# A change to a kernel

A Trainium2 kernel in raw Bass. Each change is traced through the code before it is run; then its result is given, and at the end why.

## The inputs

From the reference program:

~~~python
D_MODEL = 1024
BATCH = 1
SEQ = 512
DEPTH = 1
HEAD_DIM = 128
DN_HEADS = D_MODEL // 256
DN_WIDTH = DN_HEADS * HEAD_DIM
CONV_WIDTH = 4
CHUNK = 64
SWA_GROUPS = ((128, 1), (512, 4), (2048, 16))
N_GROUPS = 3
SWA_HEADS = D_MODEL // 256
SWA_WIDTH = SWA_HEADS * HEAD_DIM
ROPE_DIM = HEAD_DIM // 4
ROPE_THETA = 500000.0
N_BRANCHES = 2
EPS = 1e-6
NEG_INF = -1e30
IN_SIZES = (3 * DN_WIDTH, DN_WIDTH, DN_HEADS, DN_HEADS,
            N_GROUPS * SWA_WIDTH, N_GROUPS * SWA_WIDTH, N_GROUPS * SWA_WIDTH, SWA_WIDTH,
            N_BRANCHES * D_MODEL)
IN_COLS = sum(IN_SIZES)
DEPTH_2 = 2
N_MEM = 256
GRID_W = 64
Q_BLOCK = 128
NEG_INF_2 = -1e30
D_FF = 2816
MLA_HEADS = 8
MLA_Q_LORA = 256
MLA_KV_LORA = 128
MLA_NOPE = 64
MLA_ROPE = 32
MLA_QK = MLA_NOPE + MLA_ROPE
MLA_V = 64
ROPE_THETA_2 = 10000.0
SWA_HEADS_2 = 4
SWA_KV_HEADS = 2
SWA_GROUP = SWA_HEADS_2 // SWA_KV_HEADS
SWA_DH = 64
SWA_WINDOW = 128
NA_HEADS = 4
NA_DH = 64
NA_KR = 8
NA_KC = 16
MEM_HEADS = 4
def setup_inputs(seed=0):
    out = dict(first_inputs(seed))
    for name, value in second_inputs(seed + 1).items():
        if name != "x":
            out[name + "_2"] = value
    return out
def setup_inputs(seed=0):
    import zlib
    import numpy as np
    out = dict(_drawn_inputs(seed))
    spreads = {}
    factors = {'norm_w': 3.901,
     'dn_dt_bias': 8.0,
     'dn_norm_w': 5.719,
     'q_norm_w': 8.0,
     'k_norm_w': 8.0,
     'ffn1_norm_2': 4.515,
     'mla_q_norm_2': 6.844,
     'mla_kv_norm_2': 3.129,
     'mla_q_gain_2': 6.515,
     'mla_k_gain_2': 6.236,
     'swa_q_gain_2': 8.0,
     'swa_k_gain_2': 8.0,
     'swa_sink_2': 6.525,
     'na_q_gain_2': 8.0,
     'na_k_gain_2': 8.0,
     'mem_norm_x_2': 8.0,
     'mem_norm_m_2': 8.0,
     'mem_q_gain_2': 8.0,
     'mem_k_gain_2': 8.0,
     'ffn2_norm_2': 7.004}
    for name, (base, spread) in spreads.items():
        noise = np.random.default_rng([zlib.crc32(name.encode()), seed]).standard_normal(out[name].shape)
        drawn = base * np.exp(spread * noise) if base else spread * noise
        out[name] = __import__('jax').numpy.asarray(drawn.astype(out[name].dtype))
    for name, factor in factors.items():
        out[name] = (out[name] * factor).astype(out[name].dtype)
    return out
~~~

## The kernel

This version passes the check below. Parts that the changes do not touch are left out, as marked.

~~~python
import itertools
from contextlib import ExitStack, contextmanager
import numpy as np
import concourse.bass as bass
from concourse import mybir
F32 = mybir.dt.float32
F32R = mybir.dt.float32r
ALU = mybir.AluOpType
ACT = mybir.ActivationFunctionType
AX = mybir.AxisListType
P = 128
T = 512
TT = T // P
D = 1024
KT = D // P
# ... lines 16 to 18 left out
RING = 4
SLOT = 11 * P
HD = 128
# ... lines 22 to 25 left out
NG = 3
ROPE1 = HD // 4
LAYERS = 2
NMEM = 256
D_FF = 2816
FT = D_FF // P
GRID_W = 64
MLA_HEADS, NOPE, ROPE2, MLA_V = 8, 64, 32, 64
QK2 = NOPE + ROPE2
DH = 64
# ... lines 36 to 38 left out
class Tally:
    def __init__(self, credit):
        self.credit, self.count, self.turn, self.per = credit, {}, None, {}
# ... lines 42 to 47 left out
    def ready(self, s, k=1):
        self.count.setdefault((s.name, "ready"), self.credit.get(s.name, 0))
        return self._next((s.name, "ready"), k)
    def passed(self, s, value):
        self.count[(s.name, "ready")] = value
    def free(self, s, k=1):
        return self._next((s.name, "free"), k)
    @contextmanager
    def loop(self, engine, n, ready=(), free=()):
# ... lines 57 to 59 left out
        before = {k: self.count.get(k, 0) for k in per}
# ... lines 61 to 67 left out
class Scope:
    def __init__(self, nc, ctx, part, credit):
        self.nc, self.ctx, self.part, self.credit, self.sems = nc, ctx, part, credit, {}
    def sb(self, name, *shape, dtype=F32, ctx=None):
        ctx = self.ctx if ctx is None else ctx
        return ctx.enter_context(self.nc.sbuf_tensor(f"{self.part}_{name}", [P, *shape], dtype))
    def sem(self, name, credit=0):
        s = self.ctx.enter_context(self.nc.semaphore(f"{self.part}_{name}"))
        self.sems[name] = s
        if credit:
            self.credit[s.name] = credit
        return s
def psum_banks(nc, ctx):
    return [ctx.enter_context(nc.psum_tensor(f"bank{i}", [P, 512], F32)) for i in range(8)]
# ... lines 82 to 88 left out
class Shared:
    def __init__(self, nc, sc, banks, xT, ones, own_h=True, slot=SLOT):
        self.nc, self.banks, self.xT, self.ones = nc, banks, xT, ones
        with ExitStack() as loads:
            self.ring = sc.sb("weight_ring", RING, slot, ctx=loads)
        self.ring_lo = sc.sb("weight_ring_low", RING, slot, dtype=F32R)
        if own_h:
            self.h_hi = sc.sb("h_hi", KT, T, dtype=F32R)
        self.sq = sc.sb("squares", 2, T)
        self.rstd = sc.sb("rstd", T)
        self.w_full = [sc.sem(f"w_full{i}") for i in range(RING)]
        self.strip_done = sc.sem("strip_done", RING)
        if not own_h:
            self.sq_sum = sc.sb("squares_sum", T)
            self.tile_sq = sc.sb("tile_squares", 2, T)
        self.sq_step = sc.sem("sq_step")
        self.sq_summed = sc.sem("sq_summed")
        self.norm_mm = sc.sem("norm_mm")
        self.squared = sc.sem("squared")
        self.sum_mm = sc.sem("sum_mm", 2)
        self.ln_done = sc.sem("ln_done")
        self.rstd_done = sc.sem("rstd_done")
        self.h_done = sc.sem("h_done")
        self.x_done = sc.sem("x_done", 2)
        self.act_done = sc.sem("act_done", 2)
        self.silu_done = sc.sem("silu_done")
# ... lines 115 to 117 left out
    width = src.shape[-1]
# ... lines 119 to 124 left out
def norm_pool(e, seen, sh, src, width=T, wait_x=True, first=False, also=None):
# ... lines 126 to 128 left out
    for k in range(KT):
# ... lines 130 to 137 left out
        sq = sh.tile_sq[:, k % 2, 0:width]
# ... lines 139 to 143 left out
def norm_pe(e, seen, sh, width=T):
# ... lines 145 to 147 left out
def norm_at_once_act(e, seen, sh, x_load):
    for k in range(KT):
        e.wait_ge(x_load[k], 16)
        e.wait_ge(sh.sum_mm, seen.free(sh.sum_mm))
        e.activation(sh.sq[:, k % 2, :], sh.xT[:, k, :], ACT.Square).then_inc(sh.squared, 1)
    e.wait_ge(sh.sum_mm, seen.ready(sh.sum_mm, KT))
    rstd_act(e, seen, sh, T, sh.rstd)
def norm_at_once_pe(e, seen, sh):
    for k in range(KT):
        e.wait_ge(sh.squared, seen.ready(sh.squared))
        e.matmul(sh.banks[7][:, :], sh.ones[:, :], sh.sq[:, k % 2, :], start=(k == 0),
                 stop=(k == KT - 1)).then_inc(sh.sum_mm, 1)
def norm_act(e, seen, sh, width=T, rstd=None):
    e.wait_ge(sh.norm_mm, seen.ready(sh.norm_mm))
    rstd_act(e, seen, sh, width, sh.rstd if rstd is None else rstd)
def rstd_act(e, seen, sh, width, rstd):
# ... lines 164 to 166 left out
    e.activation(rstd[:, 0:width], rstd[:, 0:width], ACT.Exp, scale=-0.5).then_inc(sh.rstd_done, 1)
def norm_dve(e, seen, sh, src, out, gain, done, width=T, tiles=KT):
    e.wait_ge(sh.rstd_done, seen.ready(sh.rstd_done))
    for k in range(tiles):
        e.scalar_tensor_tensor(out=out[:, k, 0:width], in0=src[:, k, 0:width], scalar=gain[:, k:k + 1],
                               in1=sh.rstd[:, 0:width], op0=ALU.mult, op1=ALU.mult).then_inc(done, 1)
# ... lines 173 to 193 left out
def resid_dve(e, seen, sh, parts, factor):
    tiles = RING // parts
    with seen.loop(e, KT // tiles, ready=[(sh.strip_done, RING)]) as it:
# ... lines 197 to 199 left out
            e.scalar_tensor_tensor(out=x, in0=sh.banks[4 + j % 2][:, :], scalar=factor, in1=x,
                                   op0=ALU.mult, op1=ALU.add).then_inc(sh.x_done, 1)
# ... lines 202 to 207 stand in the diff
        self.h_hi, self.h_lo = sc.sb("h_hi", KT, T, dtype=F32R), sc.sb("h_lo", KT, T, dtype=F32R)
        self.a_hi, self.a_lo = ffn("act_hi", FT), ffn("act_lo", FT)
        self.w_hi_done = sc.sem("w_hi_done")
        self.w_lo_done = sc.sem("w_lo_done")
        self.g_scaled = sc.sem("gate_scaled")
        self.u_scaled = sc.sem("up_scaled")
        self.h_hi_done = sc.sem("h_hi_done")
        self.h_full = sc.sem("h_full_done")
        self.a_ready = sc.sem("act_ready")
        self.a_hi_done = sc.sem("act_hi_done")
    def high(self, at):
        return self.w_hi[:, at % 2, :]
    def low(self, at):
        return self.w_lo[:, at % RING, :]
class Halves1:
    def __init__(self, sc, w_lo):
        self.w_hi, self.w_lo = sc.sb("w_hi", 2, KT * P, dtype=F32R), w_lo
        self.elsewhere = {}
        self.w_hi_done = sc.sem("w_hi_done")
        self.w_lo_done = sc.sem("w_lo_done")
    def high(self, at):
        return self.elsewhere.get(at, self.w_hi[:, at % 2, :])
    def low(self, at):
        return self.w_lo[:, at % RING, :]
def split_strip_act(e, seen, sh, hv, at, width):
    e.wait_ge(sh.w_full[at % RING], seen.ready(sh.w_full[at % RING], 16))
    e.copy(hv.high(at)[:, 0:width], sh.ring[:, at % RING, 0:width]).then_inc(hv.w_hi_done, 1)
def split_strip_dve(e, seen, sh, hv, at, width):
    e.wait_ge(hv.w_hi_done, seen.ready(hv.w_hi_done))
    e.tensor_tensor(hv.low(at)[:, 0:width], sh.ring[:, at % RING, 0:width],
                    hv.high(at)[:, 0:width].bitcast(F32), ALU.subtract).then_inc(hv.w_lo_done, 1)
# ... lines 239 to 245 left out
def halves_here(e, seen, sh, hv, at, mixed=False):
# ... lines 247 to 258 left out
def ffn_pe(e, seen, sh, hv, at, more_norm=None):
# ... lines 260 to 302 left out
def h_high_act(e, sh, gain, done, hi, k, x_written=None):
# ... lines 304 to 306 left out
def h_low_dve(e, seen, sh, hv, gain, k, hi=None, lo=None):
# ... lines 308 to 312 left out
def ffn_act(e, seen, sh, hv, at, next_width=None, next_gain=None, x_before=2, norm=None, next_square=None):
# ... lines 314 to 320 left out
    def tile(f, j, width, split=True):
# ... lines 322 to 331 left out
    tile(0, 0, W_IN, split=False)
# ... lines 333 to 356 left out
def ffn_dve(e, seen, sh, hv, at, next_width=None, next_gain=None, norm=None, residual=None):
# ... lines 358 to 363 left out
    def tile(f, j, width, split=True):
# ... lines 365 to 377 left out
        e.tensor_tensor(hv.tmp[:, j, :], hv.up[:, :], hv.tmp[:, j, :], ALU.mult).then_inc(hv.a_ready, 1)
        e.wait_ge(hv.a_hi_done, seen.ready(hv.a_hi_done))
        e.tensor_tensor(hv.a_lo[:, f, :], hv.tmp[:, j, :], hv.a_hi[:, f, :].bitcast(F32),
                        ALU.subtract).then_inc(sh.act_done, 1)
    tile(0, 0, W_IN, split=False)
# ... lines 383 to 392 left out
    for n in range(KT):
        width = W_OUT if n < KT - 1 else next_width
        if width is not None:
            split_strip_dve(e, seen, sh, hv, at + 2 * n + 2, width)
        if next_gain is not None and n > 0:
# ... lines 398 to 402 left out
        if width is not None:
            split_strip_dve(e, seen, sh, hv, at + 2 * n + 3, width)
# ... lines 405 to 417 stand in the diff
        self.rstd = sc.sem("job_rstd_done", len(sum_banks))
        self.roped = sc.sem("job_roped")
        self.done = sc.sem("job_done", 2)
def jobs_pe_steps(e, seen, sh, jb, at, jobs, hv=None, mixed=False, early=(), sum_banks=None):
    banks = sh.banks
    sum_banks = jb.sum_banks if sum_banks is None else sum_banks
    fewer = len(jb.sum_banks) - len(sum_banks)
    for j in range(len(jobs) + 1):
        for turn in (("finish", "begin") if j in early else ("begin", "finish")):
            if turn == "begin" and j < len(jobs):
                job = jobs[j]
                r0, rn = job["rows"]
# ... lines 430 to 432 left out
                for i, part in enumerate(job["parts"]):
                    if job.get("halves"):
                        at = halves_here(e, seen, sh, hv, at, mixed)
                        for m, (off, (hi, lo)) in enumerate(part):
                            mm = halves_mm(e, banks[j % 2][:, 0:job["width"]], hv, at - 1, off // P, hi, lo,
# ... lines 438 to 442 left out
                    for m, (off, rhs) in enumerate(part):
                        mm = e.matmul(banks[j % 2][r0:r0 + rn, 0:job["width"]], w[:, off:off + rn], rhs,
                                      start=(i == 0 and m == 0),
                                      stop=(i == len(job["parts"]) - 1 and m == len(part) - 1))
                    mm.then_inc(sh.strip_done, 1)
            if turn == "finish" and j > 0:
# ... lines 449 to 457 stand in the diff
    for _ in jobs_pe_steps(e, seen, sh, jb, at, jobs, hv, mixed):
        pass
    return at + sum(len(job["parts"]) for job in jobs)
def jobs_act_steps(e, seen, sh, jb, jobs, hv=None, at=0, early=(), sum_banks=None):
    sum_banks = jb.sum_banks if sum_banks is None else sum_banks
    for j in range(len(jobs) + 1):
        for turn in (("finish", "begin") if j in early else ("begin", "finish")):
            if turn == "begin" and j < len(jobs):
                job = jobs[j]
                r0, rn = job["rows"]
                w = job["width"]
                e.wait_ge(sh.strip_done, seen.ready(sh.strip_done, len(job["parts"])))
                e.wait_ge(jb.summed, seen.free(jb.summed))
                src = sh.banks[j % 2][r0:r0 + rn, 0:w]
                if "by" in job:
# ... lines 473 to 485 stand in the diff
                e.activation(jb.rs[:, b, 0:w], jb.rs[:, b, 0:w], ACT.Exp, scale=-0.5).then_inc(jb.rstd, 1)
        yield
def jobs_act(e, seen, sh, jb, jobs, hv=None, at=0):
    for _ in jobs_act_steps(e, seen, sh, jb, jobs, hv, at):
        pass
def jobs_dve_steps(e, seen, sh, jb, jobs, hv=None, at=0, count_strips=False, early=()):
    for j in range(len(jobs) + 1):
        for turn in (("finish", "begin") if j in early else ("begin", "finish")):
            if turn == "begin" and j < len(jobs):
                job = jobs[j]
                r0, rn = job["rows"]
                w = job["width"]
                for zeros, sem in job.get("zeros", ()):
                    e.memset(zeros, 0.0).then_inc(sem, 1)
                own, bank = jb.g[r0:r0 + rn, j % 2, 0:w], sh.banks[j % 2][r0:r0 + rn, 0:w]
                strips = seen.ready(sh.strip_done, len(job["parts"])) if count_strips else None
                squared = seen.ready(jb.squared)
                e.wait_ge(jb.done, seen.free(jb.done))
                if "by" in job:
                    e.wait_ge(sh.strip_done, strips)
                    if job.get("grid"):
                        e.tensor_tensor(grid_tiles(own), grid_rows(bank), grid_rows(job["by"][r0:r0 + rn, 0:w]),
                                        ALU.mult).then_inc(jb.gained, 1)
                    else:
                        e.tensor_tensor(own, bank, job["by"][r0:r0 + rn, 0:w], ALU.mult).then_inc(jb.gained, 1)
# ... lines 511 to 516 stand in the diff
                job, b = jobs[j - 1], (j - 1) % 2
                w = job["width"]
                e.wait_ge(jb.gained, seen.ready(jb.gained))
                if job.get("rope") == "own":
                    cs, lo, hi = job["cos_sin"], slice(NOPE, QK2), slice(QK2, P)
                    e.tensor_tensor(jb.tmp[lo, :], jb.g[hi, b, :], cs[hi, :], ALU.mult).then_inc(jb.roped, 1)
                    e.tensor_tensor(jb.g[lo, b, :], jb.g[lo, b, :], cs[lo, :], ALU.mult).then_inc(jb.roped, 1)
                    e.wait_ge(jb.roped, seen.ready(jb.roped, 2))
                    e.tensor_tensor(jb.g[lo, b, :], jb.g[lo, b, :], jb.tmp[lo, :], ALU.add).then_inc(jb.roped, 1)
                    e.wait_ge(jb.roped, seen.ready(jb.roped))
                if job.get("rope") == "blocks":
                    cos, sin, lo, hi, both = job["cos"], job["sin"], slice(0, 32), slice(32, 64), slice(0, 64)
                    e.tensor_tensor(jb.tmp[lo, :], jb.g[hi, b, :], sin[hi, :], ALU.mult).then_inc(jb.roped, 1)
                    e.tensor_tensor(jb.tmp[hi, :], jb.g[lo, b, :], sin[lo, :], ALU.mult).then_inc(jb.roped, 1)
# ... lines 531 to 533 left out
                    e.tensor_tensor(jb.g[both, b, :], jb.g[both, b, :], jb.tmp[both, :], ALU.add).then_inc(jb.roped, 1)
# ... lines 535 to 540 left out
                        x = e.scalar_tensor_tensor(out=dest[r, 0:w], in0=jb.g[r, b, 0:w], scalar=job["gain"][r, :],
                                                   in1=jb.rs[r, b, 0:w], op0=ALU.mult, op1=ALU.mult)
                    else:
                        x = e.tensor_tensor(dest[r, 0:w], jb.g[r, b, 0:w], jb.rs[r, b, 0:w], ALU.mult)
                x.then_inc(jb.done, 1)
        yield
def jobs_dve(e, seen, sh, jb, jobs, hv=None, at=0):
    for _ in jobs_dve_steps(e, seen, sh, jb, jobs, hv, at):
        pass
def jobs_loop(sh, jb, at, jobs, hv=None):
    n = len(jobs)
    strips = sum(len(j["parts"]) for j in jobs)
    own = sum(j.get("rope") == "own" for j in jobs)
# ... lines 554 to 569 left out
class Attn:
    def __init__(self, sc, keys, s_banks, t_banks, o_banks, big, slots=8):
        self.sb_, self.tb, self.ob = s_banks, t_banks, o_banks
        self.keys = keys
        self.sc, self.p, self.pt = big
        self.nm = sc.sb("neg_max", slots)
        self.mx = sc.sb("row_max", slots)
        self.sums = sc.sb("row_sums", slots)
        self.es = sc.sb("sink_exp", slots)
        self.rec = sc.sb("row_recip", slots)
        self.scored = sc.sem("at_scored")
        self.biased = sc.sem("at_biased", len(s_banks))
        self.maxed = sc.sem("at_maxed")
        self.exped = sc.sem("at_exped", 2)
        self.turned = sc.sem("at_turned")
        self.pt_done = sc.sem("at_pt_done", len(t_banks))
        self.pv_done = sc.sem("at_pv_done", 2)
        self.sunk = sc.sem("at_sunk")
        self.recip = sc.sem("at_recip")
        self.o_done = sc.sem("at_o_done", len(o_banks))
# ... lines 590 to 595 left out
    banks = sh.banks
# ... lines 597 to 654 left out
    banks = sh.banks
# ... lines 656 to 692 left out
    banks = sh.banks
# ... lines 694 to 794 left out
def merged(*lists):
    out, sems = {}, {}
    for lst in lists:
        for s, k in lst:
            out[s.name] = out.get(s.name, 0) + k
            sems[s.name] = s
    return [(sems[n], k) for n, k in out.items()]
def layers_program(nc, banks, xT, const, A, out, stored):
    credit = {}
    with ExitStack() as ctx:
        sc = Scope(nc, ctx, "L", credit)
        c = lambda name: const[:, CONSTS[name][0]:CONSTS[name][0] + CONSTS[name][1]]
        ones, ones64, ident = c("ones"), c("ones64"), c("ident")
# ... lines 808 to 814 stand in the diff
        with ExitStack() as mix_memory:
            na_bias = sc.sb("na_bias", NH, 7 * P, ctx=mix_memory)
            cs2 = sc.sb("rope_cos_sin", T, ctx=mix_memory)
            swa_bias = sc.sb("swa_bias", 4, 3 * P, ctx=mix_memory)
            flat = sc.sb("area", 18 * T, ctx=mix_memory)
        mix_rounded = sc.sb("mix_rounded", 29, T, dtype=F32R)
        gains = sc.sb("gains", LAYERS, N_GAINS)
        scaled_qg = sc.sb("scaled_q_gains", LAYERS, 4)
# ... lines 823 to 828 stand in the diff
            n = int(np.prod(shape))
            ap = flat[:, used[0]:used[0] + n]
# ... lines 831 to 846 left out
        scaled = sc.sem("q_gains_scaled")
        v_done = sc.sem("v_done")
# ... lines 849 to 854 stand in the diff
        g_rstd = sc.sem("group_rstd")
        o_scaled = sc.sem("o_scaled")
# ... lines 857 to 877 left out
        def k_parts(n_strips, ks, cols, src, width=T):
            return [[(i * cols, src[:, s * ks + i, 0:width]) for i in range(ks)] for s in range(n_strips)]
        N_JOBS = 2 * MLA_HEADS + 8 + 4
# ... lines 881 to 883 left out
        def stores(kind, dst, n_groups):
            n, out = 2 * TT, {}
            for i in range(n_groups):
                swa = kind == "mix" and i in (4, 5)
                slots = range(i % 2 * n + 2 * n * swa, (i % 2 + 1) * n + 2 * n * swa)
# ... lines 889 to 894 stand in the diff
            mix_jobs = []
# ... lines 896 to 910 stand in the diff
            for i in range(4):
                mix_jobs.append(q_job(i, scaled_qg[:, layer, 1 + i // 2:2 + i // 2], h_parts, grid=i >= 2, number=jobs_before + 1 + len(mix_jobs),
                                      zeros=[(qk[DH:P, 2 * i, :], padded), (odd_q[i][0:DH, :], padded)]))
                mix_jobs.append(dict(pair, parts=h_parts, halves=True, width=T, gain=g("swak" if i < 2 else "nak"),
                                     by=sh.rstd, dest=(qk[:, 2 * i + 1, :], P), grid=i >= 2,
                                     number=jobs_before + 1 + len(mix_jobs)))
            mem_jobs = [dict(pair, parts=k_parts(1, KT, P, m_n, NMEM), width=NMEM, gain=g("memk"),
                             dest=(qk[:, 2 * i + 1, :], P), split=i == 0) for i in range(2)]
            mem_jobs[1]["needs"] = (v_done, (layer + 1) * (2 * TT + 2))
            mem_jobs += [q_job(i, scaled_qg[:, layer, 3:4], mem_parts, number=jobs_before + len(mix_jobs) + 3 + i, split=False) for i in range(2)]
            mem_jobs[2]["needs"] = (sh.h_done, layer * H_PER + 3 * KT)
            sinks = [g("sink")[:, h:h + 1] for h in range(4)]
            def units(kind):
                out = []
                for h in range(MLA_HEADS if kind == "mla" else 4):
# ... lines 926 to 972 left out
        sna_at = v_at + 4 + 5 + 2 * MLA_HEADS
# ... lines 974 to 976 left out
        strips = ffn2_at + 2 * FT + 2 * KT
# ... lines 978 to 981 left out
        with nc.Block() as block:
            @block.sync
            def _(e):
                seen = Tally(credit)
                for layer in range(LAYERS):
                    g, mix_jobs, mem_jobs, mix_units, mem_units = plans[layer]
# ... lines 988 to 1020 left out
            def _(e):
# ... lines 1022 to 1026 left out
                for layer in range(LAYERS):
                    g, mix_jobs, mem_jobs, mix_units, mem_units = plans[layer]
                    at0 = layer * strips
                    at = at0
                    def raw_norm():
                        e.wait_ge(raw_summed, layer)
                        e.matmul(banks[6][:, :], ones, raw_sum, start=True, stop=True).then_inc(raw_mm, 1)
# ... lines 1034 to 1045 left out
                    def lat_sum(k):
                        e.wait_ge(sh.squared, seen.ready(sh.squared))
# ... lines 1048 to 1076 left out
                    def rows_pe():
                        for f in range(KT):
# ... lines 1079 to 1083 left out
                            for t in range(TT):
                                mm = e.transpose(bank[:, t * P:(t + 1) * P], o_tok[:, t, f * P:(f + 1) * P], ident)
# ... lines 1086 to 1091 stand in the diff
                    assert at == at0 + mix_out_at
                    def mix_out(n, ks):
# ... lines 1094 to 1150 left out
            def _(e):
                seen = Tally(credit)
                for layer in range(LAYERS):
                    e.dma_start(gains[:, layer, :], A["gains2"][layer]).then_inc(gains_in, 16)
# ... lines 1155 to 1160 stand in the diff
                    at0 = layer * strips
                    x0 = 2 + layer * X_PER
                    def folded_norm():
                        norm_act(e, seen, sh, rstd=block_rstd)
                        e.wait_ge(fold_step, layer)
                        e.activation(fold, fold, ACT.Ln, scale=1.0 / D, bias=EPS).then_inc(sh.ln_done, 1)
                        e.wait_ge(sh.ln_done, seen.ready(sh.ln_done))
                        e.activation(fold, fold, ACT.Exp, scale=-0.5).then_inc(fold_rstd, 1)
                    def raw_square(k):
                        if k > 0:
                            e.wait_ge(raw_read, seen.free(raw_read))
                        e.activation(sh.sq[:, k % 2, :] if k else raw_sum, xT[:, k, :], ACT.Square,
                                     scale=g("block")[:, k:k + 1]).then_inc(raw_sq, 1)
# ... lines 1174 to 1183 left out
                    e.dma_start(cs2[:, :], A["cs2"]).then_inc(small, 16)
# ... lines 1185 to 1195 left out
                    def latent_rstd(n, bank, dst):
# ... lines 1197 to 1200 left out
                        e.activation(dst[:, :], dst[:, :], ACT.Exp, scale=-0.5).then_inc(sh.rstd_done, 1)
                    for k in range(3):
                        e.wait_ge(sh.strip_done, seen.ready(sh.strip_done))
                        if k < 2:
                            split_strip_act(e, seen, sh, hv, at0 + v_at + 6 + k, KT * P)
                        e.wait_ge(sh.sum_mm, seen.free(sh.sum_mm))
                        e.wait_ge(lat_scaled, 4 * layer + k + 1)
                        e.activation(sh.sq[:, k % 2, :], latents[k], ACT.Square).then_inc(sh.squared, 1)
                        if k == 0:
                            for t in range(TT):
                                e.wait_ge(vt_turned, TT * layer + t + 1)
                                e.copy(v_sna[:, t, :], banks[t][:, 0:384]).then_inc(v_done, 1)
                    latent_rstd(1, 0, lat_rstd)
# ... lines 1214 to 1219 stand in the diff
                        e.copy(v_mla[:, t, :], banks[(0, 2, 3, 4)[t]][:, :]).then_inc(v_done, 1)
                    def group_norms():
                        for i in range(3):
                            c0, n = GRP[i]
                            e.wait_ge(at_.o_done, 2 + 10 * layer + (4, 6, 8)[i])
                            for t in range(TT):
                                if t >= 2:
                                    e.wait_ge(g_sq, seen.ready(g_sq))
                                e.activation(sh.sq[:, t % 2, 0:n], o_tok[:, t, c0:c0 + n], ACT.Square,
# ... lines 1229 to 1231 left out
                            e.activation(numbers, numbers, ACT.Ln, scale=1.0 / n, bias=EPS).then_inc(g_sq, 1)
                            e.wait_ge(g_sq, seen.ready(g_sq))
                            e.activation(numbers, numbers, ACT.Exp, scale=-0.5).then_inc(g_rstd, 1)
                            yield
                    def rows_act():
                        for f in range(KT):
# ... lines 1238 to 1240 left out
                            else:
# ... lines 1242 to 1244 left out
                                e.copy(hv.h_hi[:, f, :], jb.g[:, f - 6, :]).then_inc(o_hi_done, 1)
                            yield
                    strips_before(seen, at0 + sna_at)
                    norms, rows = group_norms(), rows_act()
# ... lines 1249 to 1263 left out
                    for t in range(2):
                        e.copy(v_mem[:, t, :], banks[2 + t][:, 0:NMEM]).then_inc(v_done, 1)
# ... lines 1266 to 1287 left out
            def _(e):
# ... lines 1289 to 1295 left out
                for layer in range(LAYERS):
                    g, mix_jobs, mem_jobs, mix_units, mem_units = plans[layer]
# ... lines 1298 to 1340 left out
                    split_strip_dve(e, seen, sh, hv, at0 + v_at + 5, KT * P)
                    for k in range(3):
# ... lines 1343 to 1345 left out
                        if k < 2:
                            split_strip_dve(e, seen, sh, hv, at0 + v_at + 6 + k, KT * P)
                    e.wait_ge(sh.rstd_done, seen.ready(sh.rstd_done))
                    e.scalar_tensor_tensor(out=ckv[:, 0, :], in0=ckv[:, 0, :], scalar=g("ckv"), in1=lat_rstd[:, :],
                                           op0=ALU.mult, op1=ALU.mult).then_inc(lat_done, 1)
                    e.wait_ge(sh.strip_done, seen.ready(sh.strip_done))
# ... lines 1352 to 1360 stand in the diff
                    e.tensor_tensor(jb.tmp[lo, :], jb.g[hi, 1, :], cs2[hi, :], ALU.mult).then_inc(lat_step, 1)
                    e.tensor_tensor(jb.g[lo, 1, :], jb.g[lo, 1, :], cs2[lo, :], ALU.mult).then_inc(lat_step, 1)
                    e.wait_ge(lat_step, 3 * layer + 3)
                    e.tensor_tensor(jb.g[lo, 1, :], jb.g[lo, 1, :], jb.tmp[lo, :], ALU.add).then_inc(lat_done, 1)
# ... lines 1365 to 1389 left out
                    scales, rows = scale_groups(), rows_dve()
# ... lines 1391 to 1495 left out
def delta_banks(pe):
    first = pe.index(("E", 0, 0))
    number = [i % 8 if i < first else (i - first) % 6 for i in range(len(pe))]
    before = [max((j for j in range(i) if number[j] == number[i]), default=None) for i in range(len(pe))]
# ... lines 1500 to 1546 left out
def block1_program(nc, banks, xT, x_lo, const, A):
    credit = {}
    with ExitStack() as ctx:
        sc = Scope(nc, ctx, "B", credit)
        c = lambda name: const[:, CONSTS[name][0]:CONSTS[name][0] + CONSTS[name][1]]
        ones, ident = c("ones"), c("ident")
        sh = Shared(nc, sc, banks, xT, ones, slot=KT * P)
        jb = Jobs(sc)
        zs = sc.sb("silu_z", 2 * NH, T)
        val_first = sc.sb("first_values", TT, NH * HD)
        hv = Halves1(sc, sh.ring_lo)
# ... lines 1558 to 1574 left out
        rounded = lambda tile, *shape: place(tile * T, *shape, of=arena_r)[0]
        h_full = place(12 * T, KT, T)[0]
        dn, at = place(0, 12, T)
        dn_v, dn_q, dn_k = dn[:, 0:4, :], dn[:, 4:8, :], dn[:, 8:12, :]
        aT, at = place(at, TT, 512)
        LT, at = place(at, TT, 512)
        Dm, at = place(at, TT, 512)
        DT, at = place(at, TT, 512)
        egc, at = place(at, TT, 512)
        kbe, at = place(at, TT, 512)
        kd, at = place(at, TT, 512)
        vb, at = place(at, TT, 512)
        gU, at = place(at, 2, 512)
        bI, at = place(at, 2, 512)
        vnew, state = jb.g, jb.sq
        ba_rows = jb.tmp[0:8, :]
        val, at = place(4 * T, TT, (NG - 1) * 512)
        qk, at = place(at, 12, T)
        big = []
        for _ in range(3):
            ap, at = place(at, 2, 1280)
            big.append(ap)
        o_tok, at = place(at, TT, 512)
        o_swaT = qk[:, 0:4, :]
        late, _ = place(43 * T, 5 * T)
        assert at <= 43 * T
        merged_hi, merged_lo = rounded(4, KT, T), rounded(32, KT, T)
        dn_hi, dn_lo = rounded(24, NH, T), rounded(28, NH, T)
        swa_hi, swa_lo = rounded(16, NH, T), rounded(20, NH, T)
# ... lines 1604 to 1609 stand in the diff
        const_load = sc.sem("const_load")
        ba_copied = sc.sem("gate_rows_copied")
# ... lines 1612 to 1642 left out
        renorm_qk = [dict(src=dn[:, 4 + i, :], scale=1.0, factor=HD ** -0.5 if i < 4 else 1.0) for i in range(8)]
        renorm_o = [dict(src=dn[:, i, :], scale=1.0 / HD, factor=g("o")) for i in range(4)]
        sw_jobs = []
# ... lines 1646 to 1652 stand in the diff
                                        dest=(qk[:, (h % 2 * NG + gi) * 2 + r, :], P)))
        win = k2("win").rearrange("p (g j) -> p g j", g=NG)
# ... lines 1655 to 1676 left out
        number = {"pe": {n: i + 1 for i, n in enumerate(pe_order)},
# ... lines 1678 to 1680 left out
        def step_wait(e, engine, *name):
            e.wait_ge(sem_of[engine], number[engine][name])
        tok = lambda t: slice(t * P, (t + 1) * P)
        hd = lambda h: slice(h * P, (h + 1) * P)
        with nc.Block() as block:
# ... lines 1686 to 1722 left out
            def _(e):
# ... lines 1724 to 1794 left out
                done = [0]
# ... lines 1796 to 1888 left out
                with seen.loop(e, NG - 1, ready=[(hv.w_lo_done, 4), (v_done, TT)]):
# ... lines 1890 to 1894 left out
                                               i == 3 and k == 1)
                        mm.then_inc(sh.strip_done, 1)
# ... lines 1897 to 1902 stand in the diff
                at += 24
                for f in range(NH):
# ... lines 1905 to 1908 left out
                with seen.loop(e, KT // 2, ready=[(hv.w_lo_done, 8)], free=[(merged_done, 2)]):
                    for j in range(2):
                        e.wait_ge(merged_done, seen.free(merged_done))
                        for i in range(4):
# ... lines 1913 to 1916 left out
                            hi, lo = ((sh.h_hi, x_lo), (sh.h_hi, x_lo), (dn_hi, dn_lo), (swa_hi, swa_lo))[i]
# ... lines 1918 to 1933 left out
            def _(e):
                seen = Tally(credit)
                e.dma_start(const[:, 0:N_CONSTS], A["consts"]).then_inc(const_load, 16)
# ... lines 1937 to 1949 left out
                for k in range(KT):
                    e.wait_ge(sh.h_done, k + 1)
                    e.copy(sh.h_hi[:, k, :], h_full[:, k, :]).then_inc(h_up, 1)
# ... lines 1953 to 1955 left out
                e.copy(ba_rows[:, :], banks[5][0:8, :]).then_inc(ba_copied, 1)
# ... lines 1957 to 1983 left out
                done = [0]
                def step(*name):
                    assert act_order[done[0]] == name, (act_order[done[0]], name)
                    if done[0]:
                        e.wait_ge(act_s, done[0])
# ... lines 1989 to 1999 left out
                for lv in range(1, LEVELS):
                    for t in range(TT):
# ... lines 2002 to 2007 left out
                        e.copy(bI[:, t % 2, :], bank[:, :]).then_inc(act_s, 1)
# ... lines 2009 to 2017 left out
                for t in range(TT):
                    for what, dst in (("u", Dm), ("w", LT)):
                        step(what, t)
                        bank = bank_of(what, t)
                        e.copy(dst[:, t, :], bank[:, :]).then_inc(act_s, 1)
                for ck in range(T // CHUNK):
# ... lines 2024 to 2028 left out
                    if ck % 2:
                        if tile < TT - 1:
                            e.wait_ge(v_mm, tile + 1)
                        else:
                            e.wait_ge(sh.strip_done, seen.ready(sh.strip_done, 4))
                            for i in range(2):
                                split_strip_act(e, seen, sh, hv, V_FIRST + 4 + i, KT * P)
                        e.copy(val_first[:, tile, :], banks[6 + tile % 2][:, :]).then_inc(v_done, 1)
                e.wait_ge(act_s, len(act_order))
                renorm_act(e, seen, sh, jb, renorm_o)
                with seen.loop(e, NG - 1, ready=[(sh.strip_done, 4)] + [(s, 16) for s in sh.w_full]) as it:
                    for i in range(4):
                        e.wait_ge(sh.strip_done, seen.ready(sh.strip_done))
# ... lines 2042 to 2047 stand in the diff
                    e.copy(dn_hi[:, f, :], dn_v[:, f, :]).then_inc(branch_up, 1)
                for f in range(NH):
                    e.wait_ge(oT_done, f + 1)
                    e.copy(swa_hi[:, f, :], o_swaT[:, f, :]).then_inc(branch_up, 1)
                with seen.loop(e, KT // 2, ready=[(sh.strip_done, 8), (merged_sum, 2)] + [(s, 32) for s in sh.w_full],
                               free=[(merged_done, 2)]) as it:
                    for j in range(2):
                        e.wait_ge(merged_done, seen.free(merged_done))
                        for i, buf in enumerate((jb.g, jb.sq, None, None)):
                            e.wait_ge(sh.strip_done, seen.ready(sh.strip_done))
                            split_strip_act(e, seen, sh, hv, V_FIRST + 36 + 4 * j + i + 2, (NH if i < 2 else KT) * P)
# ... lines 2059 to 2061 left out
                        e.copy(merged_hi[:, it * 2 + j, :], jb.rs[:, 0, :]).then_inc(merged_up, 1)
# ... lines 2063 to 2066 left out
            def _(e):
# ... lines 2068 to 2070 left out
                e.sem_inc(jb.done, 2)
# ... lines 2072 to 2078 left out
                e.tensor_scalar(qg[:, :], g("q"), HD ** -0.5, None, ALU.mult).then_inc(scaled, 1)
                e.wait_ge(sh.rstd_done, seen.ready(sh.rstd_done))
                for k in range(KT + 1):
# ... lines 2082 to 2085 left out
                    if k > 0:
                        e.wait_ge(h_up, k)
                        e.tensor_tensor(x_lo[:, k - 1, :], h_full[:, k - 1, :], sh.h_hi[:, k - 1, :].bitcast(F32),
                                        ALU.subtract).then_inc(h_low, 1)
# ... lines 2090 to 2135 left out
                done = [0]
# ... lines 2137 to 2302 left out
def layout2(a):
# ... lines 2304 to 2316 left out
    sq, skk, sv = swa[..., :256], swa[..., 256:384], swa[..., 384:]
# ... lines 2318 to 2357 left out
def layout1(a):
    w = a["w_in"][0]
    o = np.cumsum([0, 1536, 512, 4, 4, 1536, 1536, 1536, 512, 2048])
    qkv, z, b, al, sq, sk, sv, sz, gates = (w[:, o[i]:o[i + 1]] for i in range(9))
# ... lines 2362 to 2389 left out
def constants():
# ... lines 2391 to 2396 left out
    cs2 = np.zeros((P, T))
# ... lines 2398 to 2421 left out
def program(nc, A, out):
    with ExitStack() as ctx:
        banks = psum_banks(nc, ctx)
        with ExitStack() as whole:
            xT = whole.enter_context(nc.sbuf_tensor("residual", [P, KT, T], F32))
        x_lo = ctx.enter_context(nc.sbuf_tensor("h_low", [P, KT, T], F32R))
# ... lines 2428 to 2443 left out
~~~

## The check

Each version is built for the chip and then run in the instruction-level simulator with its race detector on. The run must end, and the outputs must be finite and agree with the reference within bounds. A version can fail by a data race, a semaphore race, a deadlock, NaN or inf, wrong values, a read of memory that it has not written, or a refusal by the build. The simulator fills memory that was never written with NaN and refuses most reads of bytes that still belong to an earlier tile.

## Change 1, to the kernel above

~~~diff
--- before.py
+++ after.py
@@ -202,6 +202,8 @@
 class Halves:
     def __init__(self, sc, ctx_ffn, w_lo):
         self.w_hi, self.w_lo = sc.sb("w_hi", 2, SLOT, dtype=F32R), w_lo
+        with ExitStack() as rounded:
+            self.tmp_rounded = sc.sb("unsplit_rounded", 2, T, dtype=F32R, ctx=rounded)
         self.tmp = sc.sb("unsplit", 2, T)
         self.up = sc.sb("up", T)
         ffn = lambda name, n: sc.sb(name, n, T, dtype=F32R, ctx=ctx_ffn)
@@ -405,13 +407,20 @@
     if next_gain is not None:
         h_low_dve(e, seen, sh, hv, next_gain, KT - 1)
 class Jobs:
-    def __init__(self, sc, sq=None, tmp=None, sum_banks=(2, 3)):
+    def __init__(self, sc, sq=None, low=None, tmp=None, sum_banks=(2, 3)):
         self.sum_banks = sum_banks
         self.g = sc.sb("gained", 2, T)
+        with ExitStack() as rounded:
+            self.low = sc.sb("job_squares_low", 2, T, dtype=F32R, ctx=rounded) if low is None else low
         self.sq = sc.sb("job_squares", 2, T) if sq is None else sq
+        with ExitStack() as rounded:
+            self.high = sc.sb("job_squares_high", 2, T, dtype=F32R, ctx=rounded)
         self.rs = sc.sb("job_rstd", 2, T)
         self.tmp = sc.sb("rope_tmp", T) if tmp is None else tmp
         self.squared = sc.sem("job_squared")
+        self.high_done = sc.sem("job_square_high_done")
+        self.low_done = sc.sem("job_square_low_done")
+        self.ones_done = sc.sem("rounded_ones_done")
         self.gained = sc.sem("job_gained", 2)
         self.summed = sc.sem("job_summed", 2)
         self.lned = sc.sem("job_lned")
@@ -449,9 +458,12 @@
                 job, b = jobs[j - 1], (j - 1) % 2
                 ones, kn = job["ones"]
                 width = job["width"]
-                e.wait_ge(jb.squared, seen.ready(jb.squared))
+                e.wait_ge(jb.low_done, seen.ready(jb.low_done))
                 e.wait_ge(jb.rstd, seen.free(jb.rstd) + fewer)
-                e.matmul(banks[sum_banks[b % len(sum_banks)]][:, 0:width], ones[0:kn, :], jb.sq[0:kn, b, 0:width], start=True,
+                total = banks[sum_banks[b % len(sum_banks)]][:, 0:width]
+                high = job.get("high", jb.high[:, b, :])
+                e.matmul(total, jb.ones[0:kn, ones, :], high[0:kn, 0:width], start=True, stop=False)
+                e.matmul(total, jb.ones[0:kn, ones, :], jb.low[0:kn, b, 0:width], start=False,
                          stop=True).then_inc(jb.summed, 1)
         yield
 def jobs_pe(e, seen, sh, jb, at, jobs, hv=None, mixed=False):
@@ -473,13 +485,16 @@
                     e.wait_ge(jb.gained, job["number"])
                     src = jb.g[r0:r0 + rn, j % 2, 0:w]
                 e.activation(jb.sq[r0:r0 + rn, j % 2, 0:w], src, ACT.Square).then_inc(jb.squared, 1)
+                e.wait_ge(jb.squared, seen.ready(jb.squared))
+                e.wait_ge(jb.done, seen.free(jb.done))
+                high = job.get("high", jb.high[:, j % 2, :])
+                e.copy(high[r0:r0 + rn, 0:w], jb.sq[r0:r0 + rn, j % 2, 0:w]).then_inc(jb.high_done, 1)
                 if hv is not None and job.get("split", True):
                     split_strip_act(e, seen, sh, hv, at + j + 2, KT * P)
             if turn == "finish" and j > 0:
                 job, b = jobs[j - 1], (j - 1) % 2
                 w = job["width"]
                 e.wait_ge(jb.summed, seen.ready(jb.summed))
-                e.wait_ge(jb.done, seen.free(jb.done))
                 e.activation(jb.rs[:, b, 0:w], sh.banks[sum_banks[b % len(sum_banks)]][:, 0:w], ACT.Ln, scale=job["scale"],
                              bias=EPS).then_inc(jb.lned, 1)
                 e.wait_ge(jb.lned, seen.ready(jb.lned))
@@ -511,6 +526,10 @@
                 else:
                     e.wait_ge(jb.squared, squared)
                     e.tensor_scalar(own, bank, job["gain"][r0:r0 + rn, :], None, ALU.mult).then_inc(jb.gained, 1)
+                e.wait_ge(jb.high_done, seen.ready(jb.high_done))
+                high = job.get("high", jb.high[:, j % 2, :])
+                e.tensor_tensor(jb.low[r0:r0 + rn, j % 2, 0:w], jb.sq[r0:r0 + rn, j % 2, 0:w],
+                                high[r0:r0 + rn, 0:w].bitcast(F32), ALU.subtract).then_inc(jb.low_done, 1)
                 if hv is not None and job.get("split", True):
                     split_strip_dve(e, seen, sh, hv, at + j + 2, KT * P)
             if turn == "finish" and j > 0:
@@ -808,7 +827,7 @@
         sh = Shared(nc, sc, banks, xT, ones, own_h=False)
         with ExitStack() as ffn_memory:
             hv = Halves(sc, ffn_memory, sh.ring_lo)
-        jb = Jobs(sc, hv.tmp, hv.up, (2,))
+        jb = Jobs(sc, hv.tmp, hv.tmp_rounded, hv.up, (2,))
         big = [sc.sb(n, 2, T) for n in ("scores", "probs", "probsT")]
         qk = sc.sb("qk", 8, T)
         memT = sc.sb("memT", KT, NMEM)
@@ -823,6 +842,7 @@
         folded = sc.sb("folded_gains", LAYERS, KT)
         gsum = sc.sb("group_sums", 12)
         at_ = Attn(sc, T, [4, 5], [3], [6, 7], big, 8 * TT)
+        jb.ones = sc.sb("rounded_ones", 2, P, dtype=F32R)
         gain = lambda layer, name: gains[:, layer, GAINS[name][0]:GAINS[name][0] + GAINS[name][1]]
         used = [0]
         def area(*shape):
@@ -849,6 +869,7 @@
         lat_done = sc.sem("latents_done")
         lat_step = sc.sem("latents_step")
         kr_sq = sc.sem("rope_key_squared")
+        kr_low = sc.sem("rope_key_square_low")
         oT_done = sc.sem("oT_done")
         turned = sc.sem("o_turned")
         g_sq = sc.sem("group_squared")
@@ -889,6 +910,8 @@
                 out[min((i + 1) * n + 3, n_groups * n + 1)] = (
                     n, i % 2, list(slots), lambda h, i=i: dst[:, :, (2 * i + h) * DH:(2 * i + h + 1) * DH], DH, swa)
             return out
+        def key_high(layer):
+            return sh.ring_lo[:, (layer * strips + sna_at + 2) % RING, 0:T]
         def plan(layer):
             g = lambda name: gain(layer, name)
             jobs_before = 2 + layer * N_JOBS
@@ -896,15 +919,15 @@
             for h in range(MLA_HEADS):
                 tile = 2 * (h % 4)
                 mix_jobs.append(dict(parts=[[(0, cq[:, 0, :]), (P, cq[:, 1, :])]], rows=(0, P), width=T,
-                                     ones=(ones, QK2), scale=1.0 / QK2, gain=scaled_qg[:, layer, 0:1], rope="own", cos_sin=cs2,
+                                     ones=(0, QK2), scale=1.0 / QK2, gain=scaled_qg[:, layer, 0:1], rope="own", cos_sin=cs2,
                                      dest=(qk[:, tile, :], QK2), split=h == MLA_HEADS - 1,
                                      **({"needs": (v_done, layer * (2 * TT + 2) + TT + 1)} if h == 0 else {})))
                 mix_jobs.append(dict(parts=[[(0, ckv[:, 0, :])]],
-                                     rows=(0, NOPE), width=T, ones=(ones, QK2), scale=1.0 / QK2, gain=g("mlak"),
+                                     rows=(0, NOPE), width=T, ones=(0, QK2), scale=1.0 / QK2, gain=g("mlak"), high=key_high(layer),
                                      dest=(qk[:, tile + 1, :], QK2), split=h == MLA_HEADS - 1))
             h_parts = [[(k * P, (hv.h_hi[:, k, :], hv.h_lo[:, k, :])) for k in range(KT)]]
             mem_parts = [[(k * P, (mem_hi[k], mem_lo[k])) for k in range(KT)]]
-            pair = dict(rows=(0, P), ones=(ones64, P), scale=1.0 / DH)
+            pair = dict(rows=(0, P), ones=(1, P), scale=1.0 / DH)
             def q_job(i, gain, parts, **more):
                 return dict(pair, parts=parts, halves=True, width=T, gain=gain, by=sh.rstd,
                             dest_pair=(qk[:, 2 * i, :], odd_q[i]), **more)
@@ -1086,6 +1109,7 @@
                             mm.then_inc(turned, 1)
                             yield
                     rows = rows_pe()
+                    e.wait_ge(jb.ones_done, 2)
                     take_turns(mix_turns, job=jobs_pe_steps(e, seen, sh, jb, at, mix_jobs, hv, True, sums_first),
                                unit=attn_pe_steps(e, seen, sh, at_, mix_units, ident), row=rows)
                     at += 2 * MLA_HEADS + 8
@@ -1155,6 +1179,8 @@
                 e.sem_inc(jb.rstd, 1)
                 e.sem_inc(at_.exped, 2)
                 e.sem_inc(at_.pt_done, 1)
+                e.copy(jb.ones[:, 0, :], ones).then_inc(jb.ones_done, 1)
+                e.copy(jb.ones[:, 1, :], ones64).then_inc(jb.ones_done, 1)
                 table = lambda: e.preload_act_table_set("natural_log_exp_and_others")
                 for layer in range(LAYERS):
                     g, mix_jobs, mem_jobs, mix_units, mem_units = plans[layer]
@@ -1214,6 +1240,8 @@
                     seen.ready(sh.strip_done)
                     e.wait_ge(lat_scaled, 4 * layer + 4)
                     e.activation(jb.sq[NOPE:QK2, 1, :], jb.g[NOPE:QK2, 0, :], ACT.Square).then_inc(kr_sq, 1)
+                    e.wait_ge(kr_sq, 2 * layer + 1)
+                    e.copy(key_high(layer)[NOPE:QK2, :], jb.sq[NOPE:QK2, 1, :]).then_inc(kr_sq, 1)
                     latent_rstd(2, 1, cq_rstd)
                     e.wait_ge(sh.strip_done, seen.ready(sh.strip_done))
                     for t in range(TT):
@@ -1352,9 +1380,11 @@
                     e.tensor_tensor(jb.g[NOPE:P, 0, :], banks[7][NOPE:P, :], sh.rstd[NOPE:P, :], ALU.mult)\
                         .then_inc(lat_scaled, 1)
                     seen.ready(sh.strip_done)
-                    e.wait_ge(kr_sq, layer + 1)
+                    e.wait_ge(kr_sq, 2 * layer + 2)
                     e.wait_ge(small, 64 * layer + 64)
                     hi, lo = slice(QK2, P), slice(NOPE, QK2)
+                    e.tensor_tensor(jb.low[lo, 1, :], jb.sq[lo, 1, :], key_high(layer)[lo, :].bitcast(F32),
+                                    ALU.subtract).then_inc(kr_low, 1)
                     e.tensor_scalar(jb.g[NOPE:P, 1, :], jb.g[NOPE:P, 0, :], g("mlak")[NOPE:P, :], None,
                                     ALU.mult).then_inc(lat_step, 1)
                     e.wait_ge(lat_step, 3 * layer + 1)
@@ -1604,6 +1634,7 @@
         for i in range(2):
             hv.elsewhere[V_FIRST + 2 + i] = rounded(44 + 2 * i, KT * P)
         at_ = Attn(sc, 1280, [5, 6, 7], [3], [4], big)
+        jb.ones = sc.sb("rounded_ones", 1, P, dtype=F32R)
         loads = sc.sem("small_loads")
         tables = sc.sem("table_loads")
         x_load = [sc.sem(f"x_load{k}") for k in range(KT)]
@@ -1646,7 +1677,7 @@
         for h in range(NH):
             for gi in range(NG):
                 for r in range(2):
-                    sw_jobs.append(dict(halves=True, rows=(0, P), width=T, ones=(ones, P), scale=1.0 / HD,
+                    sw_jobs.append(dict(halves=True, rows=(0, P), width=T, ones=(0, P), scale=1.0 / HD,
                                         parts=[[(k * P, (sh.h_hi[:, k, :], x_lo[:, k, :])) for k in range(KT)]],
                                         gain=(qg if r == 0 else g("k"))[:, gi:gi + 1], rope="blocks",
                                         cos=k2("cos"), sin=k2("sin"),
@@ -1897,6 +1928,7 @@
                     e.wait_ge(v_done, seen.ready(v_done, TT))
                 at += 8
                 e.wait_ge(jb.done, 2 + 8 + 4)
+                e.wait_ge(jb.ones_done, 1)
                 take_turns(sw_turns, job=jobs_pe_steps(e, seen, sh, jb, at, sw_jobs, hv, False, sw_first, (2,)),
                            unit=attn_pe_steps(e, seen, sh, at_, sw_units, ident))
                 e.wait_ge(at_.o_done, 1 + NH)
@@ -2042,6 +2074,9 @@
                         split_strip_act(e, seen, sh, hv, V_FIRST + 4 + i + 2, KT * P)
                     for t in range(TT):
                         e.copy(val[:, t, bass.ds(it * 512, 512)], banks[4 + t][:, :]).then_inc(v_done, 1)
+                e.wait_ge(const_load, 16)
+                e.copy(jb.ones[:, 0, :], ones).then_inc(jb.ones_done, 1)
+                seen.ready(jb.squared, 12)
                 take_turns(sw_turns, job=jobs_act_steps(e, seen, sh, jb, sw_jobs, hv, V_FIRST + 12, sw_first, (2,)),
                            unit=attn_act_steps(e, seen, sh, at_, sw_units))
                 for f in range(NH):
~~~

### Trace

**1. Hunks in order.**
- `Halves`: `tmp_rounded` (2×T, F32R) is opened in an ExitStack that closes before `tmp` (2×T) is allocated.
- `Jobs.__init__`: adds `low`, `high` (2×T, F32R) and the semaphores `high_done`, `low_done`, `ones_done`.
- `jobs_pe_steps`: the sum becomes two matmuls (high, then low), waiting on `low_done`.
- `jobs_act_steps`: waits `squared`, then `done`, and copies to `high`. The finish half loses its `done` wait.
- `jobs_dve_steps`: waits `high_done`, writes `low = sq - high`, increments `low_done`.
- Layers: `Jobs(sc, hv.tmp, hv.tmp_rounded, hv.up, (2,))`, `jb.ones` (2×P), `kr_low`, and `key_high(layer)`, which is `sh.ring_lo[:, (layer * strips + sna_at + 2) % RING, 0:T]`.
- Plans: `ones` becomes an index; key jobs get `high=key_high(layer)`.
- Layers PE waits `ones_done` 2; ACT makes the ones, then writes `key_high` rows 64:96 with a second `kr_sq` increment; DVE waits `2 * layer + 2` and writes `jb.low` rows 64:96.
- Block 1: `jb.ones` (1×P), a PE wait on `ones_done`, an ACT copy and `seen.ready(jb.squared, 12)`.

**2. Aliases.** A tensor is deallocated when its context exits, and the next allocation of equal size takes its bytes. `tmp_rounded` therefore shares bytes with `tmp`, so in the layers `jb.low` is `jb.sq`, and the subtraction works in place. `high` shares bytes with `rs`. The same construction is already in `Shared`: `self.ring = sc.sb("weight_ring", RING, slot, ctx=loads)` is closed just before `self.ring_lo = sc.sb("weight_ring_low", RING, slot, dtype=F32R)`. Both are 4 × 1408 × 4 = 22528 bytes per partition. `split_strip_dve` fits this, since it writes `ring - high` to the same slot. The area does the same: 7T + T + 3T + 18T = 29T against `mix_rounded` 29T. So `ring_lo` slot n is the slot into which the weight strips are loaded.

**3. Is `sq`/`low` in place safe?** For job j, ACT waits `summed` free at value j+1 with credit 2, so job j-2's low matmul has finished before the square overwrites buffer j%2. The DVE subtraction waits `high_done`, which follows the square. The PE waits `low_done`. This closes at `e.wait_ge(jb.summed, seen.free(jb.summed))`.

**4. Is `high`/`rs` safe?** ACT copies `high` for j after `jb.done` has reached j+1 above its base, credit 2 included, so job j-2's DVE reads of `rs` are over. `Ln` into the same bytes follows `summed` of job j, which comes from the second matmul. Matmuls complete in program order, so the high read is over too. Moving the `done` wait earlier asks for job j-2, whose finish on every engine comes in step j-1. No cycle appears.

**5. New semaphore counts.** `kr_sq` now counts 2 per layer: ACT waits 1 then 3, DVE waits 2 then 4. They match. `ones_done` is 2 in the layers and 1 in block 1, which match the waits. In block 1, eight renorms of q and k and four of o make the 12 squares skipped by `seen.ready(jb.squared, 12)`. `renorm_act` is left out, but the list lengths agree with 12.

**6. Persistent rows of the key jobs.** A key job has `rows=(0, NOPE)` and sums QK2 = 96 rows. Rows 64:96 must survive over the eight key jobs. In `low` they lie in buffer 1; key jobs are j = 1, 3, ..., 15, which write rows 0:64 only, and query jobs use buffer 0. The `low` half survives. The high half cannot stay in `high[1]`, because `Ln` writes `rs[1]` on all rows, so it is put in `key_high`.

**7. Is the slot free when `key_high` is written?** `sna_at = v_at + 4 + 5 + 2 * MLA_HEADS`, which is v_at + 25. So sna_at + 2 = v_at + 27, the same slot modulo 4 as v_at + 3 and v_at + 7. Strip v_at + 7 is the last one that the latent loop splits (`at0 + v_at + 6 + k`, k = 1). ACT waits `lat_scaled` 4·layer + 4, which the DVE raises after reading bank 7, so the PE is finished with v_at + 7. The previous reader is closed.

**8. Does the slot stay free?** The 16 MLA jobs occupy strips v_at + 9 to v_at + 24. Those congruent to v_at + 3 are v_at + 11, 15, 19 and 23, namely j = 2, 6, 10, 14. Each is a query job with parts `(0, cq[:, 0, :]), (P, cq[:, 1, :])`, whose weights are `w[:, off:off+rn]`: columns 0:256 on 128 partitions. `key_high` covers columns 0:512 of that slot, with rows 64:96 needed until job 15. The definition of `w` and the loader are left out, but each part has a strip number, and the ring has four slots with `strip_done` credited by RING.

**9. First trip, layer 0.** The load of strip v_at + 11 is allowed once strip v_at + 7 is consumed. ACT's `e.copy(key_high(layer)[NOPE:QK2, :], ...)` is allowed after `lat_scaled` 4, which also follows v_at + 7. The DMA write to columns 0:256 and the ACT write to columns 0:512 of partitions 64:96 have no wait between them. The diff adds nothing on the sync queue. SP's load and ACT's copy here are ordered only through semaphores.

**10. Middle trip.** Job 1 writes `key_high` rows 0:64 through `e.copy(high[r0:r0 + rn, 0:w], ...)`, where job 2's strip is already loaded or loading. The PE reads w of job 2 from columns 0:256. ACT's write of job 1 has no order against that load either. The same repeats at j = 5/6, 9/10 and 13/14.

**11. Last trip.** Job 15's sum reads `key_high` in step 16. Strip sna_at + 2 is 1024 columns wide (`KT * P`) and can load once strip sna_at - 2 (job 14) is consumed, before that sum. DVE's split of it in the begin of job 16 has `summed` only up to job 14 behind it unless 16 is in `sums_first`, which is left out. An early sum would not hold back the DMA.

**12. Remaining places.** `kr_low` has no waiter, but the DVE runs in order and a later `low_done` covers its write. The float32r operands are written as F32R by ACT and DVE. The new `ones` tensors are small.

**13. Forecast.** The riskiest new access is `key_high` in a weight ring slot still in rotation. The strip load and ACT's copies meet there without an order, on every schedule; wrong sums would be only the consequence. The race detector should report a data race first. The residual doubt is the unseen loader and `w`.

Verdict before the run: it fails with a data race (chance of passing: 20 in 100).

### Result

The version failed with a data race.

~~~text
RaceCondition: Single-core race (core 0)
WRITE(L_weight_ring_low) without proper synchronization with prior op WRITE(L_weight_ring) that updates L_w_full3 to 288, but this WRITE only waited on L_w_full3 >= 272. The prior op is SDMA packets on HWDGE queue of SP (qSPDynamicHW) engines 0,1,2,3,4,5,6,7,8,9,10,11,12,13,14,15 (#185 on engine 0).
Prior Instruction I-5739 :  SP DMACopy out=[dt.float32@L_weight_ring_set+4224:[[5632, 128], [1, 256]], R64[SP_bcreg0_lo:SP_bcreg0_hi]] in=[dt.float32@w_mla_q_set:R[SP_tmp_5737][[256, 128], [1, 256]], R64[SP_bcreg0_lo:SP_bcreg0_hi]] queue=qSPDynamicHW mode=Copy oob_is_err=True cce_op=AluOpType.bypass single_packet=False ant_dge_precooked=True  update:S[L_w_full3]+=16
Current Instruction I-12558 : ACT TensorCopy wait:S[L_rope_key_squared]>=1 out=[dt.float32r@L_weight_ring_low_set+364672:[[5632, 32], [1, 512]]] in=[dt.float32@L_unsplit_set+66048:[[1024, 32], [1, 512]]]  update:S[L_rope_key_squared]++1
~~~

## Trying a fix

Steps 7 to 10 found it. SP's `w_mla_q` load into slot 3, columns 0:256, raises `L_w_full3` to 288; ACT's `key_high` copy into columns 0:512 of partitions 64:96, waiting on `L_rope_key_squared` at 1, knows only 272. A repair can put the 512 rounded columns outside the rotating ring.

~~~diff
--- before.py
+++ after.py
@@ -428,4 +428,6 @@
         self.roped = sc.sem("job_roped")
         self.done = sc.sem("job_done", 2)
+def high_parts(jb, job, b):
+    return job.get("high") or [(slice(0, job["width"]), jb.high[:, b, 0:job["width"]])]
 def jobs_pe_steps(e, seen, sh, jb, at, jobs, hv=None, mixed=False, early=(), sum_banks=None):
     banks = sh.banks
@@ -459,11 +461,13 @@
                 ones, kn = job["ones"]
                 width = job["width"]
-                e.wait_ge(jb.low_done, seen.ready(jb.low_done))
+                highs = high_parts(jb, job, b)
+                e.wait_ge(jb.low_done, seen.ready(jb.low_done, len(highs)))
                 e.wait_ge(jb.rstd, seen.free(jb.rstd) + fewer)
                 total = banks[sum_banks[b % len(sum_banks)]][:, 0:width]
-                high = job.get("high", jb.high[:, b, :])
-                e.matmul(total, jb.ones[0:kn, ones, :], high[0:kn, 0:width], start=True, stop=False)
-                e.matmul(total, jb.ones[0:kn, ones, :], jb.low[0:kn, b, 0:width], start=False,
-                         stop=True).then_inc(jb.summed, 1)
+                for cols, high in highs:
+                    e.matmul(total[:, cols], jb.ones[0:kn, ones, :], high[0:kn, :], start=True, stop=False)
+                    mm = e.matmul(total[:, cols], jb.ones[0:kn, ones, :], jb.low[0:kn, b, cols], start=False,
+                                  stop=True)
+                mm.then_inc(jb.summed, 1)
         yield
 def jobs_pe(e, seen, sh, jb, at, jobs, hv=None, mixed=False):
@@ -488,6 +492,6 @@
                 e.wait_ge(jb.squared, seen.ready(jb.squared))
                 e.wait_ge(jb.done, seen.free(jb.done))
-                high = job.get("high", jb.high[:, j % 2, :])
-                e.copy(high[r0:r0 + rn, 0:w], jb.sq[r0:r0 + rn, j % 2, 0:w]).then_inc(jb.high_done, 1)
+                for cols, high in high_parts(jb, job, j % 2):
+                    e.copy(high[r0:r0 + rn, :], jb.sq[r0:r0 + rn, j % 2, cols]).then_inc(jb.high_done, 1)
                 if hv is not None and job.get("split", True):
                     split_strip_act(e, seen, sh, hv, at + j + 2, KT * P)
@@ -527,8 +531,9 @@
                     e.wait_ge(jb.squared, squared)
                     e.tensor_scalar(own, bank, job["gain"][r0:r0 + rn, :], None, ALU.mult).then_inc(jb.gained, 1)
-                e.wait_ge(jb.high_done, seen.ready(jb.high_done))
-                high = job.get("high", jb.high[:, j % 2, :])
-                e.tensor_tensor(jb.low[r0:r0 + rn, j % 2, 0:w], jb.sq[r0:r0 + rn, j % 2, 0:w],
-                                high[r0:r0 + rn, 0:w].bitcast(F32), ALU.subtract).then_inc(jb.low_done, 1)
+                highs = high_parts(jb, job, j % 2)
+                e.wait_ge(jb.high_done, seen.ready(jb.high_done, len(highs)))
+                for cols, high in highs:
+                    e.tensor_tensor(jb.low[r0:r0 + rn, j % 2, cols], jb.sq[r0:r0 + rn, j % 2, cols],
+                                    high[r0:r0 + rn, :].bitcast(F32), ALU.subtract).then_inc(jb.low_done, 1)
                 if hv is not None and job.get("split", True):
                     split_strip_dve(e, seen, sh, hv, at + j + 2, KT * P)
@@ -911,6 +916,5 @@
                     n, i % 2, list(slots), lambda h, i=i: dst[:, :, (2 * i + h) * DH:(2 * i + h + 1) * DH], DH, swa)
             return out
-        def key_high(layer):
-            return sh.ring_lo[:, (layer * strips + sna_at + 2) % RING, 0:T]
+        key_high = [(slice(i * 256, (i + 1) * 256), hv.w_hi[:, i, KT * P:KT * P + 256]) for i in range(2)]
         def plan(layer):
             g = lambda name: gain(layer, name)
@@ -924,5 +928,5 @@
                                      **({"needs": (v_done, layer * (2 * TT + 2) + TT + 1)} if h == 0 else {})))
                 mix_jobs.append(dict(parts=[[(0, ckv[:, 0, :])]],
-                                     rows=(0, NOPE), width=T, ones=(0, QK2), scale=1.0 / QK2, gain=g("mlak"), high=key_high(layer),
+                                     rows=(0, NOPE), width=T, ones=(0, QK2), scale=1.0 / QK2, gain=g("mlak"), high=key_high,
                                      dest=(qk[:, tile + 1, :], QK2), split=h == MLA_HEADS - 1))
             h_parts = [[(k * P, (hv.h_hi[:, k, :], hv.h_lo[:, k, :])) for k in range(KT)]]
@@ -1241,6 +1245,7 @@
                     e.wait_ge(lat_scaled, 4 * layer + 4)
                     e.activation(jb.sq[NOPE:QK2, 1, :], jb.g[NOPE:QK2, 0, :], ACT.Square).then_inc(kr_sq, 1)
-                    e.wait_ge(kr_sq, 2 * layer + 1)
-                    e.copy(key_high(layer)[NOPE:QK2, :], jb.sq[NOPE:QK2, 1, :]).then_inc(kr_sq, 1)
+                    e.wait_ge(kr_sq, 3 * layer + 1)
+                    for cols, high in key_high:
+                        e.copy(high[NOPE:QK2, :], jb.sq[NOPE:QK2, 1, cols]).then_inc(kr_sq, 1)
                     latent_rstd(2, 1, cq_rstd)
                     e.wait_ge(sh.strip_done, seen.ready(sh.strip_done))
@@ -1381,9 +1386,10 @@
                         .then_inc(lat_scaled, 1)
                     seen.ready(sh.strip_done)
-                    e.wait_ge(kr_sq, 2 * layer + 2)
+                    e.wait_ge(kr_sq, 3 * layer + 3)
                     e.wait_ge(small, 64 * layer + 64)
                     hi, lo = slice(QK2, P), slice(NOPE, QK2)
-                    e.tensor_tensor(jb.low[lo, 1, :], jb.sq[lo, 1, :], key_high(layer)[lo, :].bitcast(F32),
-                                    ALU.subtract).then_inc(kr_low, 1)
+                    for cols, high in key_high:
+                        e.tensor_tensor(jb.low[lo, 1, cols], jb.sq[lo, 1, cols], high[lo, :].bitcast(F32),
+                                        ALU.subtract).then_inc(kr_low, 1)
                     e.tensor_scalar(jb.g[NOPE:P, 1, :], jb.g[NOPE:P, 0, :], g("mlak")[NOPE:P, :], None,
                                     ALU.mult).then_inc(lat_step, 1)
~~~

Columns 1024:1280 of both `w_hi` slots take no DMA, and the printed splits of this phase write only columns 0:1024. No space is added. Each half of the bank finishes its high and low products before the next `start=True`, which clears bits and keeps data. Key jobs count two on `high_done` and `low_done`, and `kr_sq` three per layer. The remaining risk is a hidden user of those tails, a loop that counts the semaphores, or a second race hidden by the first. Chance of passing: 68 in 100.

The patched version passed the check.

The run confirms that the race is gone and that the outputs agree with the reference with the halved products and the new counts; the patched version was not run on a chip. The patch cures the fault: `key_high` shares no bytes with a weight load. It keeps the split squares and adds no wait on the ring, but each key job now takes two copies, two subtractions and four matmuls. That no left-out line uses the tails of `w_hi` was a guess; the printed lines show no second place to mend.

## Why change 1 failed

A slot of a DMA-fed ring may hold a value only if every earlier load over its bytes is ordered before the value is written, and every later one waits for the value's last use. That follows from the message and from the Trainium skill's architecture page, which calls unsynchronised access to the same memory a real hazard. Before the change the shared key's square stayed in `jb.sq`, outside the ring. A chip would be harmed: the load overwrites rows 64:96, or ACT's copies overwrite job 2's weights.

The trace in hindsight. The forecast was right. Step 9 decided it, and steps 7 and 8 supplied the slot arithmetic, with which the message agrees. Step 8 rested on the left-out loader and `w`; the message settles that the load goes to that slot. Step 5 leaned on the left-out `renorm_act`, and step 11 on the left-out `sums_first`. The later overwrites named in steps 10 and 11 were not reached by the failing run; the patched version has neither, since `key_high` is no longer in the ring. Its pass also fits the closings of steps 3 to 5.

To carry over. When a change parks a long-lived value in a slot of a DMA-fed ring, list every later load that maps to that slot modulo the ring size until the last read, and find the wait that orders each one against the new writes and reads.
